# Spatial gating unit: value transposes and spatial products moved into the u-projection as between-pieces

A Trainium2 kernel in Tile, reviewed for correctness before it was run.

## The reference

~~~python
import math
import jax, jax.numpy as jnp
from jax import lax
import numpy as np
D_MODEL = 2048
BATCH = 1
SEQ = 256
DEPTH = 1
DEC_BATCH = 1
DEC_SEQ = 64
PAST_LEN = 512
CHUNK = 64
ATTN_WIDTH = 1024
SGU_WIDTH = 1024
HEAD_DIM = 64
N_HEADS = ATTN_WIDTH // HEAD_DIM
N_KV_HEADS = 2
GQA_GROUP = N_HEADS // N_KV_HEADS
WINDOW = 128
N_BAND = WINDOW // CHUNK
N_BUCKETS = 32
MAX_DISTANCE = 128
SGU_CHUNK = 128
SGU_GROUPS = 8
SGU_GROUP_CH = SGU_WIDTH // SGU_GROUPS
D_FF = 4 * D_MODEL
KV_WIDTH = N_KV_HEADS * HEAD_DIM
IN_WIDTH = ATTN_WIDTH + 2 * KV_WIDTH + 2 * SGU_WIDTH
EPS = 1e-6
NEG_INF = -1e30
kernel_name = 'hymba_swa_sink_gmlp_stream_step'
def rmsnorm(x, g):
    xf = x.astype(jnp.float32)
    y = xf * lax.rsqrt(jnp.mean(xf * xf, axis=-1, keepdims=True) + EPS)
    return (y * g.astype(jnp.float32)).astype(x.dtype)
def t5_bucket(n):
    half = N_BUCKETS // 2
    max_exact = half // 2
    offset = jnp.where(n < 0, half, 0)
    a = jnp.abs(n)
    af = jnp.maximum(a, 1).astype(jnp.float32)
    large = max_exact + (jnp.log(af / max_exact) / math.log(MAX_DISTANCE / max_exact)
                         * (half - max_exact)).astype(jnp.int32)
    large = jnp.minimum(large, half - 1)
    return offset + jnp.where(a < max_exact, a, large)
def rel_bias(table, q_pos, k_pos):
    n = q_pos[:, None] - k_pos[None, :]
    b = table[t5_bucket(n)].astype(jnp.float32)
    return jnp.transpose(b, (2, 0, 1)).reshape(N_KV_HEADS, GQA_GROUP, q_pos.shape[0], k_pos.shape[0])
def sink_attention(q, k, v, bias, sinks, valid=None):
    s = jnp.einsum('...qhgd,...khd->...hgqk', q, k).astype(jnp.float32) * (HEAD_DIM ** -0.5) + bias
    if valid is not None:
        s = jnp.where(valid, s, NEG_INF)
    sink = sinks.astype(jnp.float32)[..., None]
    m = jnp.maximum(jnp.max(s, axis=-1), sink)
    p = jnp.exp(s - m[..., None])
    w = p / (jnp.sum(p, axis=-1, keepdims=True) + jnp.exp(sink - m)[..., None])
    return jnp.einsum('...hgqk,...khd->...qhgd', w.astype(v.dtype), v)
def project(x, ln_g, w_in, q_g, k_g):
    lead = x.shape[:-1]
    z = rmsnorm(x, ln_g) @ w_in
    q = z[..., :ATTN_WIDTH].reshape(*lead, N_KV_HEADS, GQA_GROUP, HEAD_DIM)
    k = z[..., ATTN_WIDTH:ATTN_WIDTH + KV_WIDTH].reshape(*lead, N_KV_HEADS, HEAD_DIM)
    v = z[..., ATTN_WIDTH + KV_WIDTH:ATTN_WIDTH + 2 * KV_WIDTH].reshape(*lead, N_KV_HEADS, HEAD_DIM)
    zs = z[..., ATTN_WIDTH + 2 * KV_WIDTH:]
    return rmsnorm(q, q_g), rmsnorm(k, k_g), v, zs
def attn_prompt(q, k, v, table, sinks):
    b, s = q.shape[0], q.shape[1]
    n_c = s // CHUNK
    band = (N_BAND + 1) * CHUNK
    qc = q.reshape(b, n_c, CHUNK, N_KV_HEADS, GQA_GROUP, HEAD_DIM)
    pad = ((0, 0), (N_BAND * CHUNK, 0), (0, 0), (0, 0))
    kc = jnp.pad(k, pad).reshape(b, n_c + N_BAND, CHUNK, N_KV_HEADS, HEAD_DIM)
    vc = jnp.pad(v, pad).reshape(b, n_c + N_BAND, CHUNK, N_KV_HEADS, HEAD_DIM)
    kb = jnp.concatenate([kc[:, i:i + n_c] for i in range(N_BAND + 1)], axis=2)
    vb = jnp.concatenate([vc[:, i:i + n_c] for i in range(N_BAND + 1)], axis=2)
    bias = rel_bias(table, N_BAND * CHUNK + jnp.arange(CHUNK), jnp.arange(band))
    key_pos = jnp.arange(n_c)[:, None] * CHUNK + jnp.arange(band)[None, :] - N_BAND * CHUNK
    valid = (key_pos >= 0).reshape(n_c, 1, 1, 1, band)
    o = sink_attention(qc, kb, vb, bias, sinks, valid)
    return o.reshape(b, s, ATTN_WIDTH)
def attn_sample(q, k_all, v_all, table, sinks):
    b, t = q.shape[0], q.shape[1]
    n_k = k_all.shape[1]
    past = n_k - t
    bias = rel_bias(table, past + jnp.arange(t), jnp.arange(n_k))
    o = sink_attention(q, k_all, v_all, bias, sinks)
    return o.reshape(b, t, ATTN_WIDTH)
def sgu_inputs(zs, g):
    a = jax.nn.gelu(zs)
    return a[..., :SGU_WIDTH], rmsnorm(a[..., SGU_WIDTH:], g)
def sgu_mask(n):
    i = jnp.arange(n)
    return (i[None, :] // CHUNK) <= (i[:, None] // CHUNK)
def sgu_prompt(u, v, w_s, b_s):
    b, s = u.shape[0], u.shape[1]
    nb = s // SGU_CHUNK
    vb = v.reshape(b, nb, SGU_CHUNK, SGU_GROUPS, SGU_GROUP_CH)
    ws = jnp.where(sgu_mask(SGU_CHUNK)[None], w_s, 0)
    sp = jnp.einsum('gij,bnjgc->bnigc', ws, vb) + b_s.T[:, :, None]
    return u * sp.reshape(b, s, SGU_WIDTH)
def sgu_sample(u, v, w_s, b_s):
    b, t = u.shape[0], u.shape[1]
    ws = jnp.where(sgu_mask(t)[None], w_s[:, :t, :t], 0)
    sp = jnp.einsum('gij,bjgc->bigc', ws, v.reshape(b, t, SGU_GROUPS, SGU_GROUP_CH)) + b_s[:, :t].T[:, :, None]
    return u * sp.reshape(b, t, SGU_WIDTH)
def finish(x, attn_o, sgu_o, g_a, g_s, w_out, ln_ffn, w_up, w_down):
    mix = jnp.concatenate([rmsnorm(attn_o, g_a), rmsnorm(sgu_o, g_s)], axis=-1)
    x = x + mix @ w_out
    h = rmsnorm(x, ln_ffn)
    return x + jnp.square(jax.nn.relu(h @ w_up)) @ w_down
def setup_inputs(seed: int = 0) -> dict:
    key = jax.random.key(seed)
    ks = jax.random.split(key, 20)
    f32 = jnp.float32
    cache_len = min(WINDOW, PAST_LEN)
    def nrm(k, shape, scale):
        return jax.random.normal(k, shape, f32) * scale
    def gain(k, shape):
        return 1.0 + 0.05 * jax.random.normal(k, shape, f32)
    return {
        'x_prompt': nrm(ks[0], (BATCH, SEQ, D_MODEL), 1.0),
        'x_sample': nrm(ks[1], (DEC_BATCH, DEC_SEQ, D_MODEL), 1.0),
        'cache_attn_k': nrm(ks[2], (DEPTH, DEC_BATCH, cache_len, N_KV_HEADS, HEAD_DIM), 1.0),
        'cache_attn_v': nrm(ks[3], (DEPTH, DEC_BATCH, cache_len, N_KV_HEADS, HEAD_DIM), 1.0),
        'rel_bias_table': nrm(ks[4], (N_BUCKETS, N_HEADS), 0.5),
        'ln_mix_g': gain(ks[5], (DEPTH, D_MODEL)),
        'w_in': nrm(ks[6], (DEPTH, D_MODEL, IN_WIDTH), D_MODEL ** -0.5),
        'q_norm_g': gain(ks[7], (DEPTH, HEAD_DIM)),
        'k_norm_g': gain(ks[8], (DEPTH, HEAD_DIM)),
        'attn_sinks': nrm(ks[9], (DEPTH, N_KV_HEADS, GQA_GROUP), 0.5),
        'sgu_norm_g': gain(ks[10], (DEPTH, SGU_WIDTH)),
        'sgu_w': nrm(ks[11], (DEPTH, SGU_GROUPS, SGU_CHUNK, SGU_CHUNK), SGU_CHUNK ** -0.5),
        'sgu_b': 1.0 + 0.1 * jax.random.normal(ks[12], (DEPTH, SGU_GROUPS, SGU_CHUNK), f32),
        'out_norm_attn_g': gain(ks[13], (DEPTH, ATTN_WIDTH)),
        'out_norm_sgu_g': gain(ks[14], (DEPTH, SGU_WIDTH)),
        'w_out': nrm(ks[15], (DEPTH, ATTN_WIDTH + SGU_WIDTH, D_MODEL), (ATTN_WIDTH + SGU_WIDTH) ** -0.5),
        'ln_ffn_g': gain(ks[16], (DEPTH, D_MODEL)),
        'w_ffn_up': nrm(ks[17], (DEPTH, D_MODEL, D_FF), D_MODEL ** -0.5),
        'w_ffn_down': nrm(ks[18], (DEPTH, D_FF, D_MODEL), D_FF ** -0.5),
    }
def reference(x_prompt, x_sample, cache_attn_k, cache_attn_v, rel_bias_table, ln_mix_g, w_in,
              q_norm_g, k_norm_g, attn_sinks, sgu_norm_g, sgu_w, sgu_b, out_norm_attn_g,
              out_norm_sgu_g, w_out, ln_ffn_g, w_ffn_up, w_ffn_down):
    xp, xs = x_prompt, x_sample
    keep_p = min(WINDOW, xp.shape[1])
    kp_rows, vp_rows, ks_rows, vs_rows, sgu_rows = [], [], [], [], []
    for l in range(DEPTH):
        q, k, v, zs = project(xp, ln_mix_g[l], w_in[l], q_norm_g[l], k_norm_g[l])
        a_o = attn_prompt(q, k, v, rel_bias_table, attn_sinks[l])
        u, sv = sgu_inputs(zs, sgu_norm_g[l])
        s_o = sgu_prompt(u, sv, sgu_w[l], sgu_b[l])
        kp_rows.append(k[:, -keep_p:])
        vp_rows.append(v[:, -keep_p:])
        xp = finish(xp, a_o, s_o, out_norm_attn_g[l], out_norm_sgu_g[l], w_out[l],
                    ln_ffn_g[l], w_ffn_up[l], w_ffn_down[l])
        q, k, v, zs = project(xs, ln_mix_g[l], w_in[l], q_norm_g[l], k_norm_g[l])
        k_all = jnp.concatenate([cache_attn_k[l], k], axis=1)
        v_all = jnp.concatenate([cache_attn_v[l], v], axis=1)
        a_o = attn_sample(q, k_all, v_all, rel_bias_table, attn_sinks[l])
        u, sv = sgu_inputs(zs, sgu_norm_g[l])
        s_o = sgu_sample(u, sv, sgu_w[l], sgu_b[l])
        ks_rows.append(k)
        vs_rows.append(v)
        sgu_rows.append(sv)
        xs = finish(xs, a_o, s_o, out_norm_attn_g[l], out_norm_sgu_g[l], w_out[l],
                    ln_ffn_g[l], w_ffn_up[l], w_ffn_down[l])
    new_attn_k_prompt = jnp.stack(kp_rows)
    new_attn_v_prompt = jnp.stack(vp_rows)
    new_attn_k_sample = jnp.stack(ks_rows)
    new_attn_v_sample = jnp.stack(vs_rows)
    new_sgu_v_sample = jnp.stack(sgu_rows)
    return (xp, xs, new_attn_k_prompt, new_attn_v_prompt, new_attn_k_sample, new_attn_v_sample, new_sgu_v_sample)
_drawn_inputs = setup_inputs
def setup_inputs(seed=0):
    import zlib
    import numpy as np
    out = dict(_drawn_inputs(seed))
    spreads = {}
    factors = {'attn_sinks': 8.0}
    for name, (base, spread) in spreads.items():
        noise = np.random.default_rng([zlib.crc32(name.encode()), seed]).standard_normal(out[name].shape)
        drawn = base * np.exp(spread * noise) if base else spread * noise
        out[name] = __import__('jax').numpy.asarray(drawn.astype(out[name].dtype))
    for name, factor in factors.items():
        out[name] = (out[name] * factor).astype(out[name].dtype)
    return out
~~~

## The kernel before

This version passed the check below.

~~~python
from contextlib import ExitStack, nullcontext
import concourse.bass as bass
import concourse.tile as tile
from concourse import mybir
from concourse._compat import with_exitstack
from concourse.masks import make_identity
F32 = mybir.dt.float32
F32R = mybir.dt.float32r
I32 = mybir.dt.int32
AF = mybir.ActivationFunctionType
ALU = mybir.AluOpType
AX = mybir.AxisListType
P = 128
T = 320
TP = 384
TT = [(0, 128), (128, 128), (256, 64)]
DM = 2048
KT = DM // P
DFF = 8192
FB = 16
EPS = 1e-6
GELU_A = 0.044715
GELU_S = 0.7978845608028654
HD = 64
@with_exitstack
def hymba_step_kernel(ctx: ExitStack, tc: tile.TileContext, i, o):
    nc = tc.nc
    const = ctx.enter_context(tc.tile_pool(name="const", bufs=1))
    actp = ctx.enter_context(tc.tile_pool(name="actp", bufs=2))
    wp = ctx.enter_context(tc.tile_pool(name="wp", bufs=3))
    sm = ctx.enter_context(tc.tile_pool(name="sm", bufs=2))
    phase1 = ExitStack()
    at = phase1.enter_context(tc.tile_pool(name="at", bufs=2))
    dram = ctx.enter_context(tc.tile_pool(name="dram", bufs=1, space=bass.MemoryType.DRAM))
    ps_acc = ctx.enter_context(tc.tile_pool(name="ps_acc", bufs=2, space=bass.MemoryType.PSUM))
    ps_sc = ctx.enter_context(tc.tile_pool(name="ps_sc", bufs=1, space=bass.MemoryType.PSUM))
    ps_m = ctx.enter_context(tc.tile_pool(name="ps_m", bufs=2, space=bass.MemoryType.PSUM))
    def misc():
        return ps_m.tile([P, 512], F32, name="misc", tag="misc")
    def big(name):
        return actp.tile([P, KT, T], F32R, name=name, tag="A", bufs=2)
    def blk(name, shape, dt=F32):
        return actp.tile(shape, dt, name=name, tag="B", bufs=6)
    xv = i["xT"].rearrange("(kt p) t -> p kt t", p=P)
    xT = const.tile([P, KT, T], F32, name="xT")
    cols = const.tile([P, 58], F32, name="cols")
    g_mix, g_ffn = cols[:, 0:16], cols[:, 16:32]
    g_oa, g_os = cols[:, 32:40], cols[:, 40:48]
    g_q, g_k = cols[:, 48:49], cols[:, 49:50]
    g_sv = cols[:, 50:58]
    tab = const.tile([32, 16], F32, name="tab")
    oneh = sm.tile([32, 255], F32, name="oneh", tag="w1", bufs=3)
    nc.scalar.dma_start(out=cols, in_=i["cols"])
    nc.gpsimd.dma_start(out=oneh, in_=i["onehot"])
    nc.gpsimd.dma_start(out=tab, in_=i["table"])
    ident = const.tile([P, P], F32, name="ident")
    make_identity(nc, ident)
    nhalf = const.tile([P, 16], F32, name="nhalf")
    nc.vector.memset(nhalf, -0.5)
    warm = const.tile([P, 1], F32, name="warm")
    nc.scalar.activation(out=warm, in_=nhalf[:, 0:1], func=AF.Exp)
    idle = sm.tile([P, T], F32, name="idle", tag="w1", bufs=3)
    nc.vector.memset(idle, 0.0)
    warm_ps = misc()
    for _ in range(3):
        nc.tensor.matmul(out=warm_ps[:, 0:256], lhsT=idle[:, 0:128], rhs=idle[:, 0:256], start=True, stop=True)
    inv_1k = const.tile([P, 1], F32, name="inv_1k")
    nc.vector.memset(inv_1k, 1.0 / 1024)
    mean_dm = const.tile([P, P], F32R, name="mean_dm")
    nc.gpsimd.memset(mean_dm.bitcast(F32), 1.0 / DM)
    mean_1k = const.tile([P, P], F32R, name="mean_1k")
    nc.gpsimd.memset(mean_1k.bitcast(F32), 1.0 / 1024)
    mean_hd = const.tile([P, P], F32R, name="mean_hd")
    nc.gpsimd.memset(mean_hd.bitcast(F32), 0.0)
    for h in range(2):
        nc.gpsimd.memset(mean_hd[h * HD:(h + 1) * HD, h * HD:(h + 1) * HD].bitcast(F32), 1.0 / HD)
    hone = const.tile([P, 2], F32, name="hone")
    nc.vector.memset(hone, 0.0)
    nc.vector.memset(hone[0:HD, 0:1], 1.0)
    nc.vector.memset(hone[HD:P, 1:2], 1.0)
    loads, between, steps, narrow, carry = [], [], [], [], []
    def load(out, in_):
        for o_, i_ in [(out, in_)] + [between.pop(0) for _ in range(min(4, len(between)))]:
            with tc.issue_after(loads[-1].ins) if loads else nullcontext():
                loads.append(nc.sync.dma_start(out=o_, in_=i_))
    def halves(raw, hi, lo, pinned=False):
        pin = tc.keep_in_program_order if pinned else lambda ins: ins
        return (pin(nc.scalar.activation(out=hi, in_=raw, func=AF.Copy)).ins,
                pin(nc.vector.tensor_tensor(out=lo, in0=raw, in1=hi.bitcast(F32), op=ALU.subtract)).ins)
    def w_tiles():
        return (wp.tile([P, 4, 256], F32R, name="w_hi", tag="w_hi", bufs=3),
                wp.tile([P, 4, 256], F32R, name="w_lo", tag="w_lo", bufs=3))
    def products(w, k0, nk, c0, ps, rh, rl, deep=None, between_pieces={}):
        wv = w.rearrange("(kt p) n -> p kt n", p=P)
        behind = carry.pop() if carry else None
        steps.clear()
        for a in range(0, nk, 4):
            raw = (deep or wp).tile([P, 4, 256], F32, name="w_raw", tag="w_raw")
            hi, lo = w_tiles()
            load(raw, wv[:, k0 + a:k0 + a + 4, c0:c0 + 256])
            high, low = halves(raw, hi, lo)
            tail = isinstance(ps, list) and a + 4 == nk
            for k, g in [(k, g) for g in range(2) for k in range(4)] if tail else [(k, g) for k in range(4) for g in range(2)]:
                kk = a + k
                for x, (w_, r_) in enumerate(((hi, rh), (hi, rl), (lo, rh))):
                    out = ps[g][:, 0:T] if isinstance(ps, list) else ps[:, g, 0:T]
                    with tc.issue_after(behind) if behind else nullcontext():
                        mm = nc.tensor.matmul(out=out, lhsT=w_[:, k, g * P:(g + 1) * P], rhs=r_(kk),
                                              start=(kk == 0 and x == 0), stop=(kk == nk - 1 and x == 2))
            steps.append((high, low, mm.ins))
            if a // 4 in between_pieces:
                with tc.issue_after(mm.ins):
                    between_pieces[a // 4]()
                    behind = narrow[-1]
                if a + 4 == nk:
                    carry.append(behind)
    def sums(name):
        return sm.tile([P, T], F32, name=name, tag="ssq", bufs=2)
    def acc_tile():
        return ps_acc.tile([P, 2, 512], F32, name="acc", tag="acc")
    def product(w, k0, nk, c0, rh, rl, deep=None, apart=False, **kw):
        ps = [misc(), misc()] if apart else acc_tile()
        products(w, k0, nk, c0, ps, rh, rl, deep=deep, **kw)
        return ps
    def rstd_rows(sq, weight, eps):
        st = misc()
        for t in range(3):
            mm = nc.tensor.matmul(out=st[:, t:t + 1], lhsT=sq[:, t * P:(t + 1) * P], rhs=weight, start=True, stop=True)
        narrow.append(mm.ins)
        r = sm.tile([P, 3], F32, name="r_rows", tag="r_rows")
        nc.vector.tensor_scalar(out=r, in0=st[:, 0:3], scalar1=eps, scalar2=None, op0=ALU.add)
        rs = sm.tile([P, 3], F32, name="rs_rows", tag="rs_rows")
        nc.gpsimd.tensor_tensor(out=rs, in0=r, in1=nhalf[:, 0:3], op=ALU.pow)
        return rs
    def rstd(acc, mean, eps, out):
        hl = sm.tile([P, 2, T], F32R, name="n_hl", tag="w2", bufs=4)
        hi, lo = hl[:, 0], hl[:, 1]
        nc.scalar.activation(out=hi, in_=acc, func=AF.Copy)
        nc.vector.tensor_tensor(out=lo, in0=acc, in1=hi.bitcast(F32), op=ALU.subtract)
        ps = misc()
        nc.tensor.matmul(out=ps[:, 0:T], lhsT=mean, rhs=hi, start=True, stop=False)
        narrow.append(nc.tensor.matmul(out=ps[:, 0:T], lhsT=mean, rhs=lo, start=False, stop=True).ins)
        xt = sm.tile([P, 2, T], F32, name="n_xt", tag="w2", bufs=4)
        x, t = xt[:, 0], xt[:, 1]
        nc.vector.tensor_scalar(out=x, in0=ps[:, 0:T], scalar1=eps, scalar2=3e38, op0=ALU.add, op1=ALU.min)
        nc.vector.tensor_scalar(out=out.bitcast(I32), in0=x.bitcast(I32), scalar1=-0.5, scalar2=float(0x5F3759DF),
                                op0=ALU.mult, op1=ALU.add)
        for _ in range(3):
            nc.vector.tensor_tensor(out=t, in0=out, in1=out, op=ALU.mult)
            nc.vector.scalar_tensor_tensor(out=t, in0=t, scalar=-0.5, in1=x, op0=ALU.mult, op1=ALU.mult)
            nc.vector.scalar_tensor_tensor(out=out, in0=t, scalar=1.5, in1=out, op0=ALU.add, op1=ALU.mult)
        return out
    def spread(rs, out):
        bc = misc()
        for t, (t0, n) in enumerate(TT):
            mm = nc.tensor.matmul(out=bc[:, t0:t0 + n], lhsT=rs[:, t:t + 1].to_broadcast([P, P]),
                                  rhs=ident[:, 0:n], start=True, stop=True)
        narrow.append(mm.ins)
        nc.vector.tensor_copy(out=out, in_=bc[:, 0:T])
        return out
    def rstd_b(name):
        return sm.tile([P, T], F32, name=name, tag="rstd_b", bufs=2)
    def split(src, g, hi, lo, pinned=False):
        pin = tc.keep_in_program_order if pinned else lambda ins: ins
        pin(nc.scalar.activation(out=hi, in_=src, func=AF.Copy, scale=g))
        pin(nc.vector.scalar_tensor_tensor(out=lo, in0=src, scalar=g, in1=hi.bitcast(F32), op0=ALU.mult,
                                           op1=ALU.subtract))
    XH, XL = big("XH"), big("XL")
    xh, xl = (lambda k: XH[:, k]), (lambda k: XL[:, k])
    w_in = i["w_in"]
    qT = blk("qT", [P, 5, 8, 64])
    ao = blk("ao", [P, 8, T])
    kv_ps = acc_tile()
    q0_ps = ps_sc.tile([P, 2, 512], F32, name="q0_ps", tag="s_ps")
    wv = w_in.rearrange("(kt p) n -> p kt n", p=P)
    for a, n in [(a, 1) for a in range(8)] + [(a, 2) for a in range(8, KT, 2)]:
        if a % 4 == 0:
            ahead = blk("w_first", [P, 2, 4, 256])
        raw = ahead[:, :, a % 4:a % 4 + n]
        load(xT[:, a:a + n], xv[:, a:a + n])
        for k in range(n if a else 0):
            load(raw[:, :, k], wv[:, a + k, 0:2048].rearrange("p (j c) -> p j c", j=2)[:, :, 0:256])
        for k in range(a, a + n):
            split(xT[:, k], g_mix[:, k:k + 1], XH[:, k], XL[:, k], pinned=True)
        hi, lo = [t.rearrange("p (j k) c -> p j k c", j=2)[:, :, 0:n] for t in w_tiles()]
        if a:
            high, low = halves(raw, hi, lo, pinned=True)
        else:
            for j in range(2):
                load(raw[:, j, 0], wv[:, 0, j * 1024:j * 1024 + 256])
                high, low = halves(raw[:, j, 0], hi[:, j, 0], lo[:, j, 0], pinned=True)
        for x, (w_, r_) in enumerate(((hi, xh), (hi, xl), (lo, xh))):
            for j, k, g in [(j, k, g) for j in range(2) for k in range(n) for g in range(2)]:
                ps = q0_ps if j == 0 else kv_ps
                mm = nc.tensor.matmul(out=ps[:, g, 0:T], lhsT=w_[:, j, k, g * P:(g + 1) * P], rhs=r_(a + k),
                                      start=(a + k == 0 and x == 0), stop=(a + k == KT - 1 and x == 2))
        steps.append((high, low, mm.ins))
        if a == 5:
            b_ps = misc()
            with tc.issue_after(mm.ins):
                nc.tensor.matmul(out=b_ps[0:16, 0:255], lhsT=tab, rhs=oneh, start=True, stop=True)
        if a == 7:
            b_row = sm.tile([16, 255], F32, name="b_row", tag="w1", bufs=3)
            with tc.issue_after(low):
                nc.vector.tensor_copy(out=b_row, in_=b_ps[0:16, 0:255])
            b_dram = dram.tile([16, 15, 255], F32, name="b_dram")
            nc.gpsimd.dma_start(out=b_dram, in_=b_row[:, None, :].to_broadcast([16, 15, 255]))
    kvx = blk("kvx", [P, 768])
    kn = kvx[:, 0:448]
    vT = kvx[:, 448:768]
    nc.sync.dma_start(out=kn[:, 256:384], in_=i["ckT"])
    kzv = blk("kzv", [P, 1664])
    kz = kzv[:, 0:896].rearrange("p (h k) -> p h k", h=2)
    vz = kzv[:, 896:1664].rearrange("p (x h d) -> p x h d", x=6, h=2)
    cv = i["cv"].rearrange("k (h d) -> k h d", h=2)
    vC = vz[:, 5]
    nc.gpsimd.dma_start(out=vC[0:96], in_=cv[0:96])
    sinks = at.tile([P, 8], F32, name="sinks", bufs=1)
    nc.sync.dma_start(out=sinks, in_=i["sinks"])
    sgb = at.tile([P, 8, P], F32, name="sgb", bufs=1)
    wsT = at.tile([P, 8, P], F32, name="wsT", bufs=1)
    bias = at.tile([P, 2, 4, 192], F32, name="bias", bufs=1)
    HS = 15 * 255
    for hh in range(2):
        for p in range(2):
            for j in range(4):
                src = bass.AP(tensor=b_dram.tensor, offset=b_dram.offset + (4 * j + 2 * hh + p) * HS + 63,
                              ap=[[247, 8], [254, 8], [1, 192]])
                between.append((bias[hh * HD:(hh + 1) * HD, p, j], src))
    between.append((sgb.rearrange("p g i -> p (g i)"), i["sgu_b"].to_broadcast([P, 1024])))
    between.append((wsT, i["sgu_wT"]))
    ssq2 = sm.tile([P, 2, T], F32, name="ssq2", tag="w2", bufs=4)
    for k in range(0, KT, 2):
        sq = sm.tile([P, 2, T], F32, name="sq2", tag="w2", bufs=4) if k else ssq2
        with tc.issue_after(steps[min(8 + k // 2, 11)][0]):
            nc.scalar.activation(out=sq, in_=xT[:, k:k + 2], func=AF.Square)
        if k:
            nc.vector.tensor_tensor(out=ssq2, in0=ssq2, in1=sq, op=ALU.add)
    ssq = sums("ssq")
    nc.vector.tensor_tensor(out=ssq, in0=ssq2[:, 0], in1=ssq2[:, 1], op=ALU.add)
    rk, rx = rstd_b("rk"), rstd_b("rx")
    rq = at.tile([P, 4, 10], F32, name="rq", bufs=1)
    def evict_q(g, q_ps):
        qg = qT[:, :, 2 * g:2 * g + 2]
        nc.vector.tensor_tensor(out=qg.rearrange("p b a t -> p a b t"),
                                in0=q_ps[:, :, 0:T].rearrange("p a (b t) -> p a b t", b=5),
                                in1=rx.rearrange("p (b t) -> p b t", b=5)[:, None].to_broadcast([P, 2, 5, 64]),
                                op=ALU.mult)
        sq = sm.tile([P, 5, 2, 64], F32, name="qsq", tag="w2", bufs=4)
        nc.scalar.activation(out=sq, in_=qg, func=AF.Square)
        return sq
    def norm_q(g, sq):
        st = misc()
        for b in range(5):
            mm = nc.tensor.matmul(out=st[:, 2 * b:2 * b + 2], lhsT=sq[:, b].rearrange("p a t -> p (a t)"), rhs=hone,
                                  start=True, stop=True)
        narrow.append(mm.ins)
        r = at.tile([P, 10], F32, name="r_q", tag="r_q")
        nc.vector.tensor_scalar(out=r, in0=st[:, 0:10], scalar1=HD * EPS, scalar2=None, op0=ALU.add)
        nc.gpsimd.tensor_tensor(out=rq[:, g], in0=r, in1=nhalf[:, 0:10], op=ALU.pow)
    vn = {}
    def values():
        for x, (t0, n) in enumerate(((0, 128), (96, 96), (64, 96), (160, 96), (224, 96))):
            vps = misc()
            narrow.append(nc.tensor.transpose(out=vps[0:n, 0:P], in_=vT[:, t0:t0 + n], identity=ident).ins)
            vn[t0] = vz[:, x]
            nc.vector.tensor_copy(out=vn[t0][0:n], in_=vps[0:n, 0:P].rearrange("k (h d) -> k h d", h=2))
    q1_ps = product(w_in, 0, KT, 256, xh, xl, between_pieces={0: lambda: rstd(ssq, mean_dm, EPS, rx)})
    zk = sm.tile([P, T], F32, name="zk", tag="w2", bufs=4)
    nc.vector.tensor_tensor(out=zk, in0=kv_ps[:, 0, 0:T], in1=rx, op=ALU.mult)
    nc.vector.tensor_tensor(out=vT, in0=kv_ps[:, 1, 0:T], in1=rx, op=ALU.mult)
    ksq = sums("ksq")
    nc.scalar.activation(out=ksq, in_=zk, func=AF.Square)
    q0_sq = evict_q(0, q0_ps)
    q1_sq = []
    def first_norms():
        rstd(ksq, mean_hd, EPS, rk)
        norm_q(0, q0_sq)
        q1_sq.append(evict_q(1, q1_ps))
    def keys():
        for dst, c in ((kn[:, 0:256], slice(0, 256)), (kn[:, 384:448], slice(256, 320))):
            nc.vector.scalar_tensor_tensor(out=dst, in0=zk[:, c], scalar=g_k, in1=rk[:, c], op0=ALU.mult, op1=ALU.mult)
        for h in range(2):
            hs = slice(h * HD, (h + 1) * HD)
            nc.vector.tensor_scalar(out=kz[hs, h], in0=kn[hs], scalar1=g_q[hs], scalar2=None, op0=ALU.mult)
        nc.gpsimd.dma_start(out=kz[HD:P, 0], in_=kz[0:HD, 0])
        nc.gpsimd.dma_start(out=kz[0:HD, 1], in_=kz[HD:P, 1])
        nc.gpsimd.dma_start(out=o["kpT"], in_=kn[:, 128:256])
        nc.gpsimd.dma_start(out=o["ksT"], in_=kn[:, 384:448])
        nc.gpsimd.dma_start(out=o["vpT"], in_=vT[:, 128:256])
        nc.gpsimd.dma_start(out=o["vsT"], in_=vT[:, 256:320])
        values()
    q2_ps = product(w_in, 0, KT, 512, xh, xl,
                    between_pieces={0: first_norms, 1: lambda: norm_q(1, q1_sq[0]), 2: keys})
    nc.gpsimd.dma_start(out=vn[224][0:32], in_=cv[96:P])
    q2_sq = evict_q(2, q2_ps)
    blocks = [
        (0, 0, 64, 128, [(vn[0], 128)]),
        (64, 0, 128, 64, [(vn[0], 128)]),
        (128, 0, 192, 0, [(vn[0], 96), (vn[96], 96)]),
        (192, 64, 192, 0, [(vn[64], 96), (vn[160], 96)]),
        (256, 256, 192, 0, [(vC, 96), (vn[224], 96)]),
    ]
    sinks_pj = sinks.rearrange("x (p j) -> x p j", p=2)
    units = [(b, kv) for kv in range(2) for b in range(5)]
    probs, turned = {}, {}
    def scores(u):
        blk_, kv = units[u]
        q0, k0, nk, b0, parts = blocks[blk_]
        js = slice(2 * kv, 2 * kv + 2)
        s_ps = ps_sc.tile([P, 2, 512], F32, name="s_ps", tag="s_ps")
        for j in range(2):
            a = 2 * (2 * kv + j)
            for p in range(2):
                hs = slice(p * HD, (p + 1) * HD)
                mm = nc.tensor.matmul(out=s_ps[:, p, j * nk:(j + 1) * nk],
                                      lhsT=qT[hs, blk_, a:a + 2].rearrange("p a t -> p (a t)"),
                                      rhs=kz[hs, kv, k0:k0 + nk], start=True, stop=True)
        narrow.append(mm.ins)
        s = at.tile([P, 2, 2, 192], F32, name="s", tag="s", bufs=2)
        if nk < P:
            nc.gpsimd.memset(s[:, :, :, nk:P], 0.0)
        for p in range(2):
            for j in range(2):
                c = 2 * blk_ + p
                nc.vector.scalar_tensor_tensor(out=s[:, p, j, 0:nk], in0=s_ps[:, p, j * nk:(j + 1) * nk],
                                               scalar=rq[:, 2 * kv + j, c:c + 1],
                                               in1=bias[:, p, 2 * kv + j, b0:b0 + nk], op0=ALU.mult, op1=ALU.add)
        m = at.tile([P, 2, 2], F32, name="m", tag="m")
        nc.vector.tensor_reduce(out=m, in_=s[:, :, :, 0:nk], axis=AX.X, op=ALU.max)
        sk = sinks_pj[:, :, js]
        nc.vector.tensor_tensor(out=m, in0=m, in1=sk, op=ALU.max)
        nm = at.tile([P, 2, 2], F32, name="nm", tag="nm")
        nc.vector.tensor_scalar(out=nm, in0=m, scalar1=-1.0, scalar2=None, op0=ALU.mult)
        es = at.tile([P, 2, 2], F32, name="es", tag="es")
        nc.vector.tensor_tensor(out=es, in0=sk, in1=m, op=ALU.subtract)
        nc.scalar.activation(out=es, in_=es, func=AF.Exp)
        den = at.tile([P, 2, 2], F32, name="den", tag="den")
        for p in range(2):
            for j in range(2):
                nc.scalar.activation(out=s[:, p, j, 0:nk], in_=s[:, p, j, 0:nk], func=AF.Exp, bias=nm[:, p, j:j + 1],
                                     accum_out=den[:, p, j:j + 1])
        nc.vector.tensor_tensor(out=den, in0=den, in1=es, op=ALU.add)
        nc.vector.reciprocal(out=den, in_=den)
        nc.gpsimd.tensor_tensor(out=s[:, :, :, 0:nk], in0=s[:, :, :, 0:nk],
                                in1=den[:, :, :, None].to_broadcast([P, 2, 2, nk]), op=ALU.mult)
        probs[u] = s
    def turn(u):
        s, parts = probs.pop(u), blocks[units[u][0]][4]
        turned[u] = []
        for x, (v, n) in enumerate(parts):
            c = sum(n_ for _, n_ in parts[:x])
            pt = at.tile([P, 512], F32, name=f"pt{x}", tag=f"pt{x}", bufs=1)
            pt_ps = misc()
            for p in range(2):
                for j in range(2):
                    mm = nc.tensor.transpose(out=pt_ps[0:n, (2 * p + j) * P:(2 * p + j + 1) * P],
                                             in_=s[:, p, j, c:c + n], identity=ident)
            nc.vector.tensor_copy(out=pt[0:n], in_=pt_ps[0:n])
            turned[u].append((pt, v, n))
        narrow.append(mm.ins)
    def values_of(u):
        blk_, kv = units[u]
        q0, parts = blocks[blk_][0], turned.pop(u)
        o_ps = misc()
        for x, (pt, v, n) in enumerate(parts):
            for p in range(2):
                mm = nc.tensor.matmul(out=o_ps[p * HD:(p + 1) * HD, 0:256], lhsT=v[0:n, kv],
                                      rhs=pt[0:n, p * 256:(p + 1) * 256], start=(x == 0), stop=(x == len(parts) - 1))
        narrow.append(mm.ins)
        nc.scalar.activation(out=ao[:, 4 * kv:4 * kv + 4, q0:q0 + 64],
                             in_=o_ps[:, 0:256].rearrange("p (a q) -> p a q", a=4), func=AF.Copy)
    def attend(i):
        first = True
        for stage, u in ((values_of, i - 2), (scores, i), (turn, i - 1)):
            if 0 <= u < 10:
                with nullcontext() if first else tc.issue_after(narrow[-1]):
                    stage(u)
                first = False
    q3_ps = product(w_in, 0, KT, 768, xh, xl,
                    between_pieces={0: lambda: norm_q(2, q2_sq), 1: lambda: attend(0), 3: lambda: attend(1)})
    q3_sq = evict_q(3, q3_ps)
    def add_square(acc, src, first):
        if first:
            nc.scalar.activation(out=acc[:, 0:T], in_=src, func=AF.Square)
        else:
            sq = sm.tile([P, T], F32, name="sq", tag="w1", bufs=3)
            nc.scalar.activation(out=sq, in_=src, func=AF.Square)
            nc.gpsimd.tensor_tensor(out=acc[:, 0:T], in0=acc[:, 0:T], in1=sq, op=ALU.add)
    def gelu2(ps, out):
        z = sm.tile([P, 2, T], F32, name="z", tag="w2", bufs=4)
        nc.vector.tensor_tensor(out=z, in0=ps[:, :, 0:T], in1=rx[:, None, :].to_broadcast([P, 2, T]), op=ALU.mult)
        c = sm.tile([P, 2, T], F32, name="gc", tag="w2", bufs=4)
        nc.scalar.activation(out=c, in_=z, func=AF.Square)
        nc.vector.tensor_scalar(out=c, in0=c, scalar1=GELU_A, scalar2=1.0, op0=ALU.mult, op1=ALU.add)
        nc.gpsimd.tensor_tensor(out=c, in0=c, in1=z, op=ALU.mult)
        nc.scalar.activation(out=c, in_=c, func=AF.Tanh, scale=GELU_S)
        nc.vector.scalar_tensor_tensor(out=out, in0=c, scalar=1.0, in1=z, op0=ALU.add, op1=ALU.mult)
    gv = blk("gv", [P, 8, T])
    def sums_rows(name):
        t = at.tile([P, TP], F32, name=name, tag="ssq_rows", bufs=1)
        nc.gpsimd.memset(t[:, T:TP], 0.0)
        return t
    acc_v = sums_rows("acc_v")
    for g in range(4):
        v_ps = product(w_in, 0, KT, 2304 + g * 256, xh, xl, between_pieces={
            **({0: lambda: norm_q(3, q3_sq)} if g == 0 else {}),
            1: lambda: attend(2 * g + 2), 3: lambda: attend(2 * g + 3)})
        gelu2(v_ps, gv[:, 2 * g:2 * g + 2])
        for a in range(2 * g, 2 * g + 2):
            add_square(acc_v, gv[:, a], a == 0)
            nc.gpsimd.tensor_scalar(out=gv[:, a], in0=gv[:, a], scalar1=g_sv[:, a:a + 1], scalar2=None, op0=ALU.mult)
    nc.gpsimd.memset(wsT[HD:P, :, 0:HD], 0.0)
    rv = rstd_rows(acc_v, inv_1k, 4 * EPS)
    vnat = blk("vnat", [P, 2, 1024])
    vnat_s = at.tile([P, 1024], F32, name="vnat_s", bufs=1)
    nc.gpsimd.memset(vnat_s[HD:P], 0.0)
    for t, (t0, n) in enumerate(TT):
        for h in range(2):
            vps = misc()
            for a in range(4):
                nc.tensor.transpose(out=vps[0:n, a * P:(a + 1) * P], in_=gv[:, 4 * h + a, t0:t0 + n], identity=ident)
            dst = vnat[:, t] if t < 2 else vnat_s[0:HD]
            nc.scalar.activation(out=dst[:, h * 512:(h + 1) * 512], in_=vps[0:n], func=AF.Copy, scale=rv[0:n, t:t + 1])
    nc.gpsimd.dma_start(out=o["sgu_v"], in_=vnat_s[0:HD])
    for g in range(8):
        sp_ps = misc()
        cs = slice(g * P, (g + 1) * P)
        for b in range(2):
            nc.tensor.matmul(out=sp_ps[:, b * P:(b + 1) * P], lhsT=vnat[:, b, cs], rhs=wsT[:, g], start=True, stop=True)
        nc.tensor.matmul(out=sp_ps[:, 256:T], lhsT=vnat_s[:, cs], rhs=wsT[:, g, 0:HD], start=True, stop=True)
        nc.vector.tensor_tensor(out=gv[:, g, 0:256].rearrange("p (b i) -> p b i", b=2),
                                in0=sp_ps[:, 0:256].rearrange("p (b i) -> p b i", b=2),
                                in1=sgb[:, g, None, :].to_broadcast([P, 2, P]), op=ALU.add)
        nc.vector.tensor_tensor(out=gv[:, g, 256:T], in0=sp_ps[:, 256:T], in1=sgb[:, g, 0:HD], op=ALU.add)
    acc_s = sums("acc_s")
    rs_a, rm_a = [], rstd_b("rm_a")
    u_pieces = {0: {1: lambda: attend(10), 3: lambda: attend(11)}, 3: {0: lambda: rs_a.append(rstd_rows(acc_a, inv_1k, EPS)), 2: lambda: spread(rs_a[0], rm_a)}}
    SH = SL = None
    for g in range(4):
        u_ps = product(w_in, 0, KT, 1280 + g * 256, xh, xl, between_pieces=u_pieces.get(g, {}))
        if g == 0:
            acc_a = sums_rows("acc_a")
            AH, AL = blk("AH", [P, 8, T], F32R), blk("AL", [P, 8, T], F32R)
            SH, SL = blk("SH", [P, 8, T], F32R), blk("SL", [P, 8, T], F32R)
        for x in range(2):
            a, (high, low, _) = 2 * g + x, steps[2 * x + 1]
            with tc.issue_after(high), tc.issue_after(low):
                split(ao[:, a], g_oa[:, a:a + 1], AH[:, a], AL[:, a])
        for x, a in enumerate(range(3 * g, min(3 * g + 3, 8))):
            with tc.issue_after(steps[x][0]):
                add_square(acc_a, ao[:, a], a == 0)
        gu = sm.tile([P, 2, T], F32, name="gu", tag="w2", bufs=4)
        gelu2(u_ps, gu)
        sp = gv[:, 2 * g:2 * g + 2]
        nc.vector.scalar_tensor_tensor(out=sp, in0=sp, scalar=0.5, in1=gu, op0=ALU.mult, op1=ALU.mult)
        for a in range(2 * g, 2 * g + 2):
            add_square(acc_s, gv[:, a], a == 0)
            split(gv[:, a], g_os[:, a:a + 1], SH[:, a], SL[:, a])
    phase1.close()
    wf = ctx.enter_context(tc.tile_pool(name="wf", bufs=7))
    H2H, H2L = big("H2H"), big("H2L")
    acc_x = sums("acc_x")
    rm_s = rstd_b("rm_s")
    for half, (hi, lo, rm) in enumerate(((AH, AL, rm_a), (SH, SL, rm_s))):
        for g in range(8):
            ps = product(i["w_out"], 8 * half, 8, g * 256, lambda k: hi[:, k], lambda k: lo[:, k], wf)
            t = sm.tile([P, 2, T], F32, name="to", tag="w2", bufs=4)
            nc.vector.tensor_tensor(out=t, in0=ps[:, :, 0:T], in1=rm[:, None, :].to_broadcast([P, 2, T]), op=ALU.mult)
            x1 = xT[:, 2 * g:2 * g + 2]
            nc.vector.tensor_tensor(out=x1, in0=x1, in1=t, op=ALU.add)
            if half == 0 and g == 2:
                rstd(acc_s, mean_1k, EPS, rm_s)
            if half == 1:
                for k in range(2 * g, 2 * g + 2):
                    split(xT[:, k], g_ffn[:, k:k + 1], H2H[:, k], H2L[:, k])
                    add_square(acc_x, xT[:, k], k == 0)
    r2 = rstd(acc_x, mean_dm, EPS, rstd_b("r2"))
    hh_, hl_ = (lambda k: H2H[:, k]), (lambda k: H2L[:, k])
    yv = o["yT"].rearrange("(kt p) t -> p kt t", p=P)
    nb = DFF // (FB * P)
    for b in range(nb):
        FH = [blk(f"FH{h}", [P, 8, T], F32R) for h in range(2)]
        FL = [blk(f"FL{h}", [P, 8, T], F32R) for h in range(2)]
        for g in range(FB // 2):
            ps = product(i["w_up"], 0, KT, (b * FB + 2 * g) * P, hh_, hl_, wf)
            t = sm.tile([P, 2, T], F32, name="tf", tag="w2", bufs=4)
            nc.vector.scalar_tensor_tensor(out=t, in0=ps[:, :, 0:T], scalar=0.0, in1=r2[:, None, :].to_broadcast([P, 2, T]),
                                           op0=ALU.max, op1=ALU.mult)
            nc.scalar.activation(out=t, in_=t, func=AF.Square)
            fs = slice(2 * (g % 4), 2 * (g % 4) + 2)
            fh, fl = FH[g // 4][:, fs], FL[g // 4][:, fs]
            nc.scalar.activation(out=fh, in_=t, func=AF.Copy)
            nc.vector.tensor_tensor(out=fl, in0=t, in1=fh.bitcast(F32), op=ALU.subtract)
        fh_, fl_ = (lambda k: FH[k // 8][:, k % 8]), (lambda k: FL[k // 8][:, k % 8])
        for g in range(8):
            last, end = b == nb - 1, b == nb - 1 and g == 7
            ps = product(i["w_down"], b * FB, FB, g * 256, fh_, fl_, wf, apart=end)
            parts = [(2 * g, 1, ps[0][:, None, 0:T]), (2 * g + 1, 1, ps[1][:, None, 0:T])] if end else \
                [(2 * g, 2, ps[:, :, 0:T])]
            for a, n, p in parts:
                nc.vector.tensor_tensor(out=xT[:, a:a + n], in0=xT[:, a:a + n], in1=p, op=ALU.add)
                if last:
                    nc.sync.dma_start(out=yv[:, a:a + n], in_=xT[:, a:a + n])
def _onehot():
    import numpy as np
    lo = [0, 1, 2, 3, 4, 5, 6, 7, 8, 12, 16, 23, 32, 46, 64, 91]
    e = np.zeros((32, 255), np.float32)
    for m in range(255):
        n = 191 - m
        b = max(x for x in range(16) if lo[x] <= abs(n))
        e[b + (16 if n < 0 else 0), m] = 1.0
    return e
_OUTS = {"yT": [2048, 320], "kpT": [128, 128], "ksT": [128, 64], "vpT": [128, 128], "vsT": [128, 64],
         "sgu_v": [64, 1024]}
def kernel(**inputs):
    import numpy as np
    import concourse.bacc as _bacc
    from concourse.bass_utils import run_bass_kernel_spmd as _run
    f = {k: np.asarray(v) for k, v in inputs.items()}
    c = np.ascontiguousarray
    def col(g, n):
        return g.reshape(n, 128).T
    sink = f["attn_sinks"][0].reshape(4, 2, 2)
    feeds = {
        "xT": c(np.concatenate([f["x_prompt"][0], f["x_sample"][0]], 0).T),
        "cols": c(np.concatenate([
            col(f["ln_mix_g"][0], 16), col(f["ln_ffn_g"][0], 16),
            col(f["out_norm_attn_g"][0], 8), col(f["out_norm_sgu_g"][0], 8),
            np.tile(f["q_norm_g"][0], 2)[:, None], np.tile(f["k_norm_g"][0], 2)[:, None],
            col(f["sgu_norm_g"][0], 8)], 1)),
        "ckT": c(f["cache_attn_k"][0, 0].reshape(128, 128).T),
        "cv": c(f["cache_attn_v"][0, 0].reshape(128, 128)),
        "sinks": c(np.repeat(sink.transpose(1, 2, 0).reshape(2, 8), 64, 0)),
        "onehot": _onehot(),
        "table": c(f["rel_bias_table"]),
        "sgu_b": c(f["sgu_b"][0].reshape(1, 1024)),
        "sgu_wT": c(f["sgu_w"][0].transpose(2, 0, 1)),
        "w_in": c(f["w_in"][0]),
        "w_out": c(f["w_out"][0]),
        "w_up": c(f["w_ffn_up"][0]),
        "w_down": c(f["w_ffn_down"][0]),
    }
    nc = _bacc.Bacc("TRN2", target_bir_lowering=False, num_devices=1)
    i = {k: nc.dram_tensor("in_" + k, v.shape, mybir.dt.from_np(v.dtype), kind="ExternalInput").ap()
         for k, v in feeds.items()}
    o = {k: nc.dram_tensor("out_" + k, s, F32, kind="ExternalOutput").ap() for k, s in _OUTS.items()}
    with tile.TileContext(nc, schedule_with_timeline_sim=True) as tc:
        hymba_step_kernel(tc, i, o)
    r = _run(nc, [{"in_" + k: v for k, v in feeds.items()}], core_ids=[0]).results[0]
    g = {k: np.asarray(r["out_" + k]) for k in _OUTS}
    y = c(g["yT"].T)
    def heads(a):
        return c(a.T).reshape(1, 1, a.shape[1], 2, 64)
    return (y[0:256].reshape(1, 256, 2048), y[256:320].reshape(1, 64, 2048),
            heads(g["kpT"]), heads(g["vpT"]), heads(g["ksT"]), heads(g["vsT"]),
            g["sgu_v"].reshape(1, 1, 64, 1024))
~~~

## The change

The spatial half of the gating unit used to run as a block of small tensor-engine work between the v projections and the u projections. This version cuts it into pieces, `by_rows` (normalise and transpose v to rows) and `spatial` (the per-group sequence mixing), and hands them to the u products through `u_pieces`. The narrow work and its PSUM evictions then overlap the weight loads, splits and wide matmuls of the u projection. The row statistics of v also move, to follow the last attention stage in `last_values`.

~~~diff
--- before.py
+++ after.py
@@ -410,33 +410,49 @@
         for a in range(2 * g, 2 * g + 2):
             add_square(acc_v, gv[:, a], a == 0)
             nc.gpsimd.tensor_scalar(out=gv[:, a], in0=gv[:, a], scalar1=g_sv[:, a:a + 1], scalar2=None, op0=ALU.mult)
     nc.gpsimd.memset(wsT[HD:P, :, 0:HD], 0.0)
-    rv = rstd_rows(acc_v, inv_1k, 4 * EPS)
     vnat = blk("vnat", [P, 2, 1024])
     vnat_s = at.tile([P, 1024], F32, name="vnat_s", bufs=1)
     nc.gpsimd.memset(vnat_s[HD:P], 0.0)
-    for t, (t0, n) in enumerate(TT):
-        for h in range(2):
-            vps = misc()
+    rv = []
+    def by_rows(*ths):
+        for t, h in ths:
+            (t0, n), vps = TT[t], misc()
             for a in range(4):
-                nc.tensor.transpose(out=vps[0:n, a * P:(a + 1) * P], in_=gv[:, 4 * h + a, t0:t0 + n], identity=ident)
+                mm = nc.tensor.transpose(out=vps[0:n, a * P:(a + 1) * P], in_=gv[:, 4 * h + a, t0:t0 + n],
+                                         identity=ident)
             dst = vnat[:, t] if t < 2 else vnat_s[0:HD]
-            nc.scalar.activation(out=dst[:, h * 512:(h + 1) * 512], in_=vps[0:n], func=AF.Copy, scale=rv[0:n, t:t + 1])
-    nc.gpsimd.dma_start(out=o["sgu_v"], in_=vnat_s[0:HD])
-    for g in range(8):
-        sp_ps = misc()
-        cs = slice(g * P, (g + 1) * P)
-        for b in range(2):
-            nc.tensor.matmul(out=sp_ps[:, b * P:(b + 1) * P], lhsT=vnat[:, b, cs], rhs=wsT[:, g], start=True, stop=True)
-        nc.tensor.matmul(out=sp_ps[:, 256:T], lhsT=vnat_s[:, cs], rhs=wsT[:, g, 0:HD], start=True, stop=True)
-        nc.vector.tensor_tensor(out=gv[:, g, 0:256].rearrange("p (b i) -> p b i", b=2),
-                                in0=sp_ps[:, 0:256].rearrange("p (b i) -> p b i", b=2),
-                                in1=sgb[:, g, None, :].to_broadcast([P, 2, P]), op=ALU.add)
-        nc.vector.tensor_tensor(out=gv[:, g, 256:T], in0=sp_ps[:, 256:T], in1=sgb[:, g, 0:HD], op=ALU.add)
+            nc.scalar.activation(out=dst[:, h * 512:(h + 1) * 512], in_=vps[0:n], func=AF.Copy,
+                                 scale=rv[0][0:n, t:t + 1])
+        narrow.append(mm.ins)
+        if ths[-1] == (2, 1):
+            nc.gpsimd.dma_start(out=o["sgu_v"], in_=vnat_s[0:HD])
+    def spatial(*gs):
+        for g in gs:
+            sp_ps = misc()
+            cs = slice(g * P, (g + 1) * P)
+            for b in range(2):
+                nc.tensor.matmul(out=sp_ps[:, b * P:(b + 1) * P], lhsT=vnat[:, b, cs], rhs=wsT[:, g], start=True,
+                                 stop=True)
+            mm = nc.tensor.matmul(out=sp_ps[:, 256:T], lhsT=vnat_s[:, cs], rhs=wsT[:, g, 0:HD], start=True, stop=True)
+            nc.vector.tensor_tensor(out=gv[:, g, 0:256].rearrange("p (b i) -> p b i", b=2),
+                                    in0=sp_ps[:, 0:256].rearrange("p (b i) -> p b i", b=2),
+                                    in1=sgb[:, g, None, :].to_broadcast([P, 2, P]), op=ALU.add)
+            nc.vector.tensor_tensor(out=gv[:, g, 256:T], in0=sp_ps[:, 256:T], in1=sgb[:, g, 0:HD], op=ALU.add)
+        narrow.append(mm.ins)
+    def last_values():
+        attend(11)
+        with tc.issue_after(narrow[-1]):
+            rv.append(rstd_rows(acc_v, inv_1k, 4 * EPS))
     acc_s = sums("acc_s")
     rs_a, rm_a = [], rstd_b("rm_a")
-    u_pieces = {0: {1: lambda: attend(10), 3: lambda: attend(11)}, 3: {0: lambda: rs_a.append(rstd_rows(acc_a, inv_1k, EPS)), 2: lambda: spread(rs_a[0], rm_a)}}
+    u_pieces = {
+        0: {1: lambda: attend(10), 3: last_values},
+        1: {0: lambda: by_rows((0, 0), (1, 0)), 1: lambda: by_rows((2, 0), (0, 1)),
+            2: lambda: by_rows((1, 1), (2, 1)), 3: lambda: spatial(0, 1)},
+        2: {0: lambda: spatial(2, 3), 1: lambda: spatial(4, 5), 2: lambda: spatial(6, 7)},
+        3: {0: lambda: rs_a.append(rstd_rows(acc_a, inv_1k, EPS)), 2: lambda: spread(rs_a[0], rm_a)}}
     SH = SL = None
     for g in range(4):
         u_ps = product(w_in, 0, KT, 1280 + g * 256, xh, xl, between_pieces=u_pieces.get(g, {}))
         if g == 0:
~~~

## The check

The check is the build for the chip, then a run in the instruction-level simulator with its race detector on. The run must end, and the outputs must be finite and agree with the reference within bounds. The ways it can end:

A. it passes
B. a data race: two accesses to the same memory (SBUF, PSUM or DRAM) that nothing orders, a PSUM bank conflict among them
C. a semaphore race: a wait that different increments can meet, or an increment or clear that is not ordered with a wait and can change what the wait sees
D. deadlock or hang: instructions wait on each other for ever, whether the build finds the cycle, the simulator stops, or the run times out
E. NaN or inf turns up in an output or on the way
F. wrong values: finite, but they differ from the reference by more than the check allows
G. a read of memory that was never written or still holds another tile's data, or an access out of bounds
H. the build refuses the kernel: no space, an operand or instruction that the hardware rules do not allow, or a check of the builder such as low-precision accumulation
I. the chip stops the program with an error

## The review, before the run

**Tag "B" slots (least trusted).** `blk` gives every tile tag "B" with `bufs=6`, and a slot is taken at the first write.

Before the change, `vnat` was written while kvx, kzv, qT, ao and gv were live, making six. It was finished before SL needed a place.

After the change, the first writes run in this order:
- kvx, kzv, qT, ao, gv.
- AH and AL, through `split(ao[:, a], ...)` in the body of g == 0.
- SH and SL, through `split(gv[:, a], ..., SH[:, a], SL[:, a])` in the same body.
- `vnat`, in the `by_rows` pieces of product g = 1.

The early `vnat = blk(...)` call reserves nothing. By the time SL is written, kvx, qT and kzv have been given back. The six slots hold ao, gv, AH, AL, SH and SL, so `vnat` is a seventh live tile.

**Can any of the six be freed first?**
- AH, AL, SH and SL are read by the `w_out` products.
- gv is read by `by_rows` itself and by the gate up to g = 3.
- ao is read by `add_square(acc_a, ao[:, a], ...)` up to g = 2 and by `split(ao[:, a], ...)` up to g = 3. Both sit under `tc.issue_after(...)` on the weight halves of products 2 and 3.

**Do those halves ever issue?** Piece 0 of product 1 is `by_rows((0, 0), (1, 0))`.
- It fills both "misc" PSUM tiles (`bufs=2`). Both evictions write `vnat` and have no slot.
- Piece 1, `by_rows((2, 0), (0, 1))`, needs a third misc tile and cannot get one.
- `behind = narrow[-1]` then holds the a = 8 matmuls of product 1 behind transposes that never issue.
- `w_hi` and `w_lo` have three buffers. The steps a = 8 and a = 12 of product 1 and a = 0 of product 2 take them.
- The second `halves` of product 2 cannot run. The last `add_square` on ao, placed after `steps[1][0]`, waits on it, and ao's release waits on that.

The cycle closes: `vnat` → ao release → later weight steps → product 1 matmuls → misc slot → `vnat` eviction. It should be reported when the kernel is built.

**Data order (a second fault, masked by the first).** The loop body still gates `sp = gv[:, 2 * g:2 * g + 2]` straight after product g.
- At g = 0 this multiplies gv[:, 0:2] by u before `by_rows` reads it. SH and SL blocks 0 and 1 are split from unmixed values.
- At g = 1 the gate hits gv[:, 2:4], while `spatial(2, 3)` only runs in product 2.
- Groups 4 to 7 are mixed in time; groups 0 to 3 are not.
- With more slots, `sgu_v` channels 0 to 255 and both y outputs would be finite but wrong. Program order defines the dependencies, so this is a wrong value and not a race.

**Checked and safe.**
- `acc_v` and `acc_a` share "ssq_rows" with one buffer. `last_values` reads acc_v before the acc_a memset is traced.
- `rv[0]` is appended in product 0, piece 3, before its first use in product 1.
- `vnat_s[HD:P]` is cleared by memset and `by_rows((2, h))` fills the rest, so the 128-row contraction reads no unwritten bytes. The `sgu_v` DMA follows (2, 1).
- `wsT[HD:P, :, 0:HD]` is still cleared before any `spatial`.
- PSUM is 4 + 2 + 2 = 8 banks, unchanged. Each misc tile is one bank, and the matmul widths of 128, 64 and 128 columns fit.
- The groups in one misc bank of `by_rows` or `spatial` are single matmuls or transposes with nothing accumulating between them. The bits cleared by a later start, as the Trainium skill's "PSUM — Partial Sum Buffer" describes, do no harm here.
- Semaphores are generated by the framework; no manual counts change.
- Transpose and matmul shapes, dtypes and the GpSimd operands (SBUF only) are as in the passing version.

Chances: A 1%, B 1%, C 1%, D 84%, E 1%, F 9%, G 1%, H 2%, I 0%.

Forecast: D.

## The result

The version deadlocked.

~~~text
DeadlockException: Deadlock detected!
Tile vnat_1919 (needed by I-2150, InstActivation from kernel.py::425) is waiting for a slot of tag 'B' of pool 'actp' (bufs=6); all of that tag's slots are held by AH_2081, AL_2082, SH_2083, SL_2084, ao_120, gv_1020.
Tile misc_2187 (needed by I-2188, InstMatmult from kernel.py::422) is waiting for a slot of tag 'misc' (without tag= or offset=, a tile's tag is its name) of pool 'ps_m' (bufs=2); all of that tag's slots are held by misc_2145, misc_2151.
Tile w_hi_2361 (needed by I-2364, InstActivation from kernel.py::88) is waiting for a slot of tag 'w_hi' (without tag= or offset=, a tile's tag is its name) of pool 'wp' (bufs=3); all of that tag's slots are held by w_hi_2200, w_hi_2243, w_hi_2319.
Tile w_raw_2505 (needed by I-2508, InstDMACopy from kernel.py::85) is waiting for a slot of tag 'w_raw' (without tag= or offset=, a tile's tag is its name) of pool 'wp' (bufs=3); all of that tag's slots are held by w_raw_2360, w_raw_2402, w_raw_2444.
If the tiles on a line above must be live at the same time, raise bufs= for their tag or give some of them another tag.
  line 564, in kernel: with tile.TileContext(nc, schedule_with_timeline_sim=True) as tc:
~~~

## The repair

A later version passed the same check. Against the failing version:

~~~diff
--- before.py
+++ after.py
@@ -452,13 +452,19 @@
             2: lambda: by_rows((1, 1), (2, 1)), 3: lambda: spatial(0, 1)},
         2: {0: lambda: spatial(2, 3), 1: lambda: spatial(4, 5), 2: lambda: spatial(6, 7)},
         3: {0: lambda: rs_a.append(rstd_rows(acc_a, inv_1k, EPS)), 2: lambda: spread(rs_a[0], rm_a)}}
-    SH = SL = None
+    gus = {}
+    def gate(g):
+        sp = gv[:, 2 * g:2 * g + 2]
+        nc.vector.scalar_tensor_tensor(out=sp, in0=sp, scalar=0.5, in1=gus[g], op0=ALU.mult, op1=ALU.mult)
+        for a in range(2 * g, 2 * g + 2):
+            add_square(acc_s, gv[:, a], a == 0)
+            nc.scalar.activation(out=SH[:, a], in_=gv[:, a], func=AF.Copy, scale=g_os[:, a:a + 1])
     for g in range(4):
         u_ps = product(w_in, 0, KT, 1280 + g * 256, xh, xl, between_pieces=u_pieces.get(g, {}))
         if g == 0:
             acc_a = sums_rows("acc_a")
             AH, AL = blk("AH", [P, 8, T], F32R), blk("AL", [P, 8, T], F32R)
-            SH, SL = blk("SH", [P, 8, T], F32R), blk("SL", [P, 8, T], F32R)
+            SH = blk("SH", [P, 8, T], F32R)
         for x in range(2):
             a, (high, low, _) = 2 * g + x, steps[2 * x + 1]
             with tc.issue_after(high), tc.issue_after(low):
@@ -466,15 +472,14 @@
         for x, a in enumerate(range(3 * g, min(3 * g + 3, 8))):
             with tc.issue_after(steps[x][0]):
                 add_square(acc_a, ao[:, a], a == 0)
-        gu = sm.tile([P, 2, T], F32, name="gu", tag="w2", bufs=4)
-        gelu2(u_ps, gu)
-        sp = gv[:, 2 * g:2 * g + 2]
-        nc.vector.scalar_tensor_tensor(out=sp, in0=sp, scalar=0.5, in1=gu, op0=ALU.mult, op1=ALU.mult)
-        for a in range(2 * g, 2 * g + 2):
-            add_square(acc_s, gv[:, a], a == 0)
-            split(gv[:, a], g_os[:, a:a + 1], SH[:, a], SL[:, a])
+        if g:
+            gate(g - 1)
+        gus[g] = sm.tile([P, 2, T], F32, name="gu", tag="w2", bufs=4)
+        gelu2(u_ps, gus[g])
+    gate(3)
     phase1.close()
     wf = ctx.enter_context(tc.tile_pool(name="wf", bufs=7))
+    SL = blk("SL", [P, 8, T], F32R)
     H2H, H2L = big("H2H"), big("H2L")
     acc_x = sums("acc_x")
     rm_s = rstd_b("rm_s")
@@ -485,6 +490,9 @@
             nc.vector.tensor_tensor(out=t, in0=ps[:, :, 0:T], in1=rm[:, None, :].to_broadcast([P, 2, T]), op=ALU.mult)
             x1 = xT[:, 2 * g:2 * g + 2]
             nc.vector.tensor_tensor(out=x1, in0=x1, in1=t, op=ALU.add)
+            if half == 0:
+                nc.vector.scalar_tensor_tensor(out=SL[:, g], in0=gv[:, g], scalar=g_os[:, g:g + 1],
+                                               in1=SH[:, g].bitcast(F32), op0=ALU.mult, op1=ALU.subtract)
             if half == 0 and g == 2:
                 rstd(acc_s, mean_1k, EPS, rm_s)
             if half == 1:
~~~

## Which parts matter

Each of these was run through the same check:

- only the part of the repair at lines 455 to 455 (from `SH = SL = None`) of the failing version: deadlocked, as before
- only the part of the repair at lines 488 to 488 (from `if half == 0 and g == 2:`) of the failing version: deadlocked, as before
- the repair without its part at lines 461 to 461 (from `SH, SL = blk("SH", [P, 8, T], F32R), blk("SL", [P, 8, T], F32R)`) of the failing version: passed the check
- the repair without its part at lines 488 to 488 (from `if half == 0 and g == 2:`) of the failing version: was refused by the build ("  line 569, in kernel: with tile.TileContext(nc, schedule_with_timeline_sim=True) as tc:")

## Why

**The fault.** Tag "B" has `bufs=6`, and a tile takes its slot at its first write. The change moved `vnat`'s first write from before the u loop into `u_pieces[1]`, after the body of g == 0. That body already writes four other tiles of the tag: `AH` and `AL` through `split(ao[:, a], g_oa[:, a:a + 1], AH[:, a], AL[:, a])`, and `SH` and `SL` through `split(gv[:, a], g_os[:, a:a + 1], SH[:, a], SL[:, a])`.

In code order, the holders `ao`, `gv`, `AH`, `AL`, `SH` and `SL` are first written, and the waiter `vnat` comes seventh. In the earlier version the spatial block had finished with `vnat` before the loop, so six slots were enough.

**Why no slot comes free.** All six holders have readers later in the code than the waiter. The first one due to end is `ao`. Its remaining readers are the `add_square` calls and splits of later trips, which are tied to later weight steps.

Tile and instruction numbers run in code order, so the message can be counted out:

- misc_2145 and misc_2151 are six numbers apart: a tile, four transposes and an activation. They are the two tiles of `by_rows((0, 0), (1, 0))`. I-2150 evicts the first into `vnat` and waits.
- Numbers 2157 to 2186 are the a = 4 step of product 1: three tiles, a load, two halves and 24 matmuls. So misc_2187 is the first tile of `by_rows((2, 0), (0, 1))`, a third tile on a tag with two slots.
- `behind = narrow[-1]` puts the a = 8 matmuls behind those transposes. Counting on, w_hi_2200 and w_hi_2243 are steps a = 8 and a = 12 of product 1. w_hi_2319 is a = 0 of product 2, and the waiting w_hi_2361 is its a = 4.
- In the body of g == 2, `add_square(acc_a, ao[:, a], a == 0)` for a = 7 is issued after `steps[1][0]`. That is I-2364, the instruction waiting for w_hi_2361.

So `vnat` waits for `ao`, `ao` for I-2364, I-2364 for the product 1 matmuls, those for misc_2187, and misc_2187 for the eviction into `vnat`. The w_raw line is loads queueing behind this.

**The repair.** `if g: gate(g - 1)` moves `SH`'s first write into the body of g == 1, after `vnat`'s. `SL` is first written in the `w_out` loop. By count, `vnat` is then fifth, `SH` sixth, and `SL` finds a slot once `vnat` or `ao` is done. This lowers the number of tiles live at once, so it is a cure.

It also mends a second fault that the deadlock hid. The failing loop gated `gv[:, 0:2]` before `by_rows` read it, and gated `gv[:, 2:4]` before `spatial(2, 3)`. With the gate one trip later, every gate follows its mixing.

**What the part runs decide.**

- Dropping the edit of `SH, SL = blk(...)` still passes. The extra `SL` tile is never written and takes no slot; the call alone reserves none.
- The part at line 455 alone defines `gus` and `gate` in place of `SH = SL = None` and calls neither, and it deadlocks as before. The part at line 488 alone also deadlocks.
- Without the part at 488 the build refuses the kernel. Nothing then writes `SL`, though half 1 reads it. The printed line does not state the reason.

**Not settled.** No run separates the late `SH` from the late `SL`. By count, delaying `SL` alone would already give `vnat` the sixth slot, and a seventh buffer, if space allows, might give it a seventh. Both are not run, and both would leave the gating order wrong. No run shows those wrong values.

## On a chip

The build stops at the deadlock, so this version gives no program to run on a chip; the cycle lies in the code's slots and ordering edges, and an instruction stream that carried the same waits could not finish either. The gating order behind it would produce finite wrong values on a chip as well. Both statements rest on the code and the tool message; neither was run on a chip.

## The review in hindsight

The forecast was right, and so was the mechanism. The deciding step was "The early `vnat = blk(...)` call reserves nothing", together with the list of first writes in code order. That made `vnat` the seventh live tile, and the six holders it named are the six in the message.

The review then asked whether any holder could end early and followed `ao` to `steps[1][0]` of product 2. It predicted that steps a = 8 and a = 12 of product 1 and a = 0 of product 2 would hold the three `w_hi` buffers. The tile numbers count out to exactly those steps.

One side count is loose: "`vnat` was written while kvx, kzv, qT, ao and gv were live, making six". The last readers of `kvx` are in `keys()`, in an earlier product, and the last reader of `qT` is `scores(9)`, in the last v product, so the code does not show either live at that point. Nothing in the forecast depended on it.

The separate finding on gating order agrees with the repair, which delays the gate by one trip. No run shows the wrong values by themselves.

## What to carry to other kernels

When work is moved later so that it overlaps another stage, list the first writes of each shared tag again in code order and count the live tiles at each one. The place of the tile() call does not count: `vnat_1919` was made before `AH_2081` and still waited for a slot that `AH_2081` and others held, and a run with an extra, never written `SL` tile still passed. If a tile lacks a slot, follow each holder's last reader through every ordering edge and see whether it lies behind the waiter. Check as well that in-place updates of a shared buffer still come on the right side of its moved readers and writers.
